# A change to a kernel

A Trainium2 kernel in Tile for eight cores. Each change is traced through the code before it is run; then its result is given, and at the end why.

## The inputs

From the reference program:

~~~python
D_MODEL = 1024
BATCH = 1
SEQ = 512
DEPTH = 2
N_MIXERS = 2
N_MLSTM_LAYERS = (DEPTH + 1) // 2
N_CONV_LAYERS = DEPTH // 2
M_HEADS = 4
M_DV = D_MODEL // M_HEADS
M_DQK = M_DV // 2
M_QK_WIDTH = 2 * M_HEADS * M_DQK
M_V_WIDTH = M_HEADS * M_DV
M_IN_WIDTH = M_QK_WIDTH + M_V_WIDTH + M_V_WIDTH + 2 * M_HEADS
M_CONV_K = 4
M_CHUNK = 64
FGATE_BIAS = 3.0
C_KERNEL = 31
D_FF = 2816
F_CONV_K = 3
EPS = 1e-6
kernel_name = "hybrid_mlstm_conformer_convffn"
_first_inputs = setup_float32
_narrow_inputs = setup_float32
~~~

The reference program's inputs, by name, type and shape, before any split over the cores:

~~~text
x: bfloat16 [1, 512, 1024]
norm_mix: bfloat16 [2, 1024]
norm_ffn: bfloat16 [2, 1024]
norm_final: bfloat16 [1024]
m_w_in: bfloat16 [1, 1024, 3080]
m_conv_w: bfloat16 [1, 4, 1024]
m_conv_b: bfloat16 [1, 1024]
m_b_gates: bfloat16 [1, 8]
m_head_norm: bfloat16 [1, 1024]
m_w_out: bfloat16 [1, 1024, 1024]
c_w_in: bfloat16 [1, 1024, 2048]
c_b_in: bfloat16 [1, 2048]
c_dw_w: bfloat16 [1, 31, 1024]
c_dw_b: bfloat16 [1, 1024]
c_ln_g: bfloat16 [1, 1024]
c_ln_b: bfloat16 [1, 1024]
c_w_out: bfloat16 [1, 1024, 1024]
c_b_out: bfloat16 [1, 1024]
f_w_up: bfloat16 [2, 1024, 5632]
f_conv_w: bfloat16 [2, 3, 5632]
f_conv_b: bfloat16 [2, 5632]
f_w_down: bfloat16 [2, 2816, 1024]
~~~

## The kernel

This version passes the check below. Parts that the changes do not touch are left out, as marked.

~~~python
import math
from concourse import bass, mybir
BF = mybir.dt.bfloat16
F32 = mybir.dt.float32
I16 = mybir.dt.int16
A = mybir.AluOpType
ACT = mybir.ActivationFunctionType
AX = mybir.AxisListType
ALL = ("core_a", "core_b", "hbm")
EPS = 1e-6
D = 1024
KP = (118, 117, 117)
NBANK = 7
NPE = 21
def input_shard_spec():
    return {
        "norm_ffn": (None, ALL),
        "norm_final": (ALL,),
        "m_head_norm": (None, ALL),
        "m_w_out": (None, None, ALL),
        "c_dw_w": (None, None, ALL),
        "c_dw_b": (None, ALL),
# ... lines 23 to 25 left out
        "c_b_out": (None, ALL),
        "f_w_down": (None, None, ALL),
    }
class Lazy:
    def __init__(self, vt, shadow, chain):
        self.vt, self.shadow, self.chain = vt, shadow, chain
    def _with(self, name, *a, **k):
        f = getattr(self.shadow, name)
        return Lazy(self.vt, f(*a, **k), self.chain + [(name, a, k)])
    def __getitem__(self, key):
        return self._with("__getitem__", key)
    def rearrange(self, *a, **k):
        return self._with("rearrange", *a, **k)
    @property
    def shape(self):
        return self.shadow.shape
    @property
    def dtype(self):
        return self.shadow.dtype
    def resolve(self, banks):
        ap = banks[self.vt.bank]
        for name, a, k in self.chain:
            ap = getattr(ap, name)(*a, **k)
        return ap
class VTile:
    def __init__(self):
        self.bank, self.left, self.free_at = None, 0, 0.0
class Op:
    def __init__(self, eng, cost, emits):
        self.eng, self.cost, self.emits = eng, cost, emits
        self.deps, self.succ, self.vts = {}, [], set()
        self.lat, self.bias, self.start, self.end = 0.0, 0.0, None, None
        self.prio = 0.0
        self.send = 0
class Sched:
    XE = 0.17
    def __init__(self, nc, banks, shadow):
        self.nc, self.banks, self.shadow = nc, banks, shadow
        self.ops, self.hist = [], {}
        self.bias = 0.0
        self.grp = None
    def psum(self):
        vt = VTile()
        return Lazy(vt, self.shadow, [])
    def _span(self, ap):
        if isinstance(ap, Lazy):
            return ("ps", id(ap.vt)), 0, 1 << 30
        t = ap.tensor
        isz = 4 if ap.dtype == F32 else 2
        tsz = 4 if t.dtype == F32 else 2
        fs = tsz
        for n in t.shape[1:]:
            fs *= n
        off = ap.offset
        if not isinstance(off, int):
            return t.name, 0, 1 << 30
        lo = (off * isz) % fs
        ext = sum(abs(st) * (n - 1) for st, n in list(ap.ap)[1:])
        return t.name, lo, lo + (ext + 1) * isz
    def _touch(self, op, ap, write):
        if isinstance(ap, Lazy):
            op.vts.add(ap.vt)
        key, lo, hi = self._span(ap)
        h = self.hist.setdefault(key, [])
        for l, r, o, w in h:
            if (w or write) and l < hi and lo < r and o is not op:
                op.deps[o] = True
        if write:
            h[:] = [e for e in h if not (lo <= e[0] and e[1] <= hi and e[2] is not op)]
        h.append((lo, hi, op, write))
    def rec(self, eng, cost, fn, reads, writes):
        op = Op(eng, cost, [fn])
        op.bias = self.bias
        for r in reads:
            self._touch(op, r, False)
        for w in writes:
            self._touch(op, w, True)
        self.ops.append(op)
        return op
    @staticmethod
    def _isap(x):
        return isinstance(x, Lazy) or (hasattr(x, "tensor") and hasattr(x, "ap"))
    def call(self, eng, obj, method, a, k):
        reads, writes = [], []
        for i, x in enumerate(a):
            if self._isap(x):
                (writes if i == 0 else reads).append(x)
        for n, x in k.items():
            if self._isap(x):
                (writes if n in ("out", "accum_out") else reads).append(x)
        cost = self.cost(eng, method, a, k, reads, writes)
        banks = self.banks
        def res(x):
            return x.resolve(banks) if isinstance(x, Lazy) else x
        def fn():
            getattr(obj, method)(*[res(x) for x in a], **{n: res(x) for n, x in k.items()})
        if method == "matmul":
            o = writes[0]
            last = self.grp
            if last and self.ops and self.ops[-1] is last and last.wkey is o.vt and len(last.emits) < 4:
                last.emits.append(fn)
                last.cost += cost
                for r in reads:
                    self._touch(last, r, False)
                last.deps.pop(last, None)
                return last
            op = self.rec(eng, cost, fn, reads, writes)
            op.wkey = o.vt
            self.grp = op
            return op
        return self.rec(eng, cost, fn, reads, writes)
    def cost(self, eng, method, a, k, reads, writes):
        n = 1
        big = max(reads + writes, key=lambda x: self._n(x))
        n = self._n(writes[0])
        if eng == "PE":
            rhs = k["rhs"]
            if rhs.dtype == F32:
                return max(4 * rhs.shape[-1], 450) / 1.95e3
            return max(rhs.shape[-1], 26) / 1.95e3
        if eng == "DVE":
            n = self._n(big) if method in ("tensor_reduce",) else n
            ps = any(isinstance(x, Lazy) for x in reads)
            f32 = any(x.dtype == F32 and self._n(x) > 4 for x in reads)
            if method == "tensor_tensor_scan":
                return 0.06 + 2 * n / 960
            if method == "scalar_tensor_tensor":
                return 0.07 + n / 960 + (0.06 if self._isap(k.get("scalar")) else 0)
            if method == "tensor_tensor":
                return 0.07 + n / 960 * (1 if ps or f32 else 0.5)
            if method == "tensor_reduce":
                return 0.09
            m = 1 if ps else 0.5
            return 0.065 + n / 960 * m + (0.06 if n > 16 and self._isap(k.get("scalar1")) else 0)
        if eng == "ACT":
            c = 0.08 + n / 1400 + (0 if any(isinstance(x, Lazy) for x in reads) else 0.045)
            c += 0.093 * (self._isap(k.get("scale")) + self._isap(k.get("bias")))
            return c + (0.09 if "accum_out" in k else 0)
        if method == "tensor_tensor" and k.get("op") == A.pow:
            return 0.34 + 0.16 * n
        return 0.1 + n * 0.0024
    @staticmethod
    def _n(x):
        n = 1
        for d in x.shape[1:]:
            n *= d
        return n
    def loaded(self, ap, t):
        op = self.rec("LOAD", 0.0, lambda: None, [], [ap])
        op.lat = t
        op.deps.clear()
        return op
    def run(self, dummy):
        ops = self.ops
        for o in ops:
            for d in o.deps:
                d.succ.append(o)
            for vt in o.vts:
                vt.left += 1
        for o in reversed(ops):
            o.prio = o.cost + o.lat + max([s.prio + (self.XE if s.eng != o.eng else 0) for s in o.succ], default=o.bias)
        need = {o: len(o.deps) for o in ops}
        early = {o: 0.0 for o in ops}
        free = {e: 0.0 for e in ("PE", "DVE", "ACT", "Pool", "LOAD", "DMA")}
        free.update(Pool=0.8, ACT=1.6)
        cand = {e: [] for e in free}
        for o in ops:
            if not need[o]:
                cand[o.eng].append(o)
        bank_free = [0.0] * NBANK
        order, left = [], len(ops)
        def bank_time(o):
            t = 0.0
            new = [vt for vt in o.vts if vt.bank is None]
            if new:
                avail = sorted(b for b in bank_free if b is not None)
                if len(avail) < len(new):
                    return None
                t = avail[len(new) - 1]
            return t
        while left:
            best = None
            for e, lst in cand.items():
                pick = None
                t0 = None
                for o in lst:
                    bt = bank_time(o)
                    if bt is None:
                        continue
                    st = max(free[e], early[o], bt)
                    t0 = st if t0 is None else min(t0, st)
                if t0 is None:
                    continue
                for o in lst:
                    bt = bank_time(o)
                    if bt is None:
                        continue
                    st = max(free[e], early[o], bt)
                    if st <= t0 + 0.04 and (pick is None or o.prio > pick[1].prio):
                        pick = (st, o)
                if best is None or pick[0] < best[0]:
                    best = pick
            assert best is not None, "no bank left"
            st, o = best
            cand[o.eng].remove(o)
            for vt in sorted([vt for vt in o.vts if vt.bank is None], key=id):
                b = min((x, i) for i, x in enumerate(bank_free) if x is not None)[1]
                vt.bank = b
                bank_free[b] = None
            o.start = st
            o.end = st + o.cost
            if o.eng != "LOAD":
                free[o.eng] = o.end
            fin = o.end + o.lat
            if o.send:
                d0 = max(o.end + 0.5, free["DMA"])
                free["DMA"] = d0 + o.send / 360e3 + 0.02
                fin = free["DMA"] + 0.5
            for vt in o.vts:
                vt.left -= 1
                if not vt.left:
                    bank_free[vt.bank] = fin + 0.1
            for s in o.succ:
                early[s] = max(early[s], fin + (self.XE if s.eng != o.eng else 0.0))
                need[s] -= 1
                if not need[s]:
                    cand[s.eng].append(s)
            order.append(o)
            left -= 1
        order.sort(key=lambda o: o.start)
        self.order = order
        pe = 1.6
        for o in order:
            if o.eng == "PE":
                gap = o.start - pe
                if pe == 1.6:
                    gap *= 0.6
                if gap > 0.4:
                    for _ in range(int((gap - 0.25) / 0.135)):
                        dummy()
                pe = o.end
            for fn in o.emits:
                fn()
class Eng:
    def __init__(self, sch, name, obj):
        self._s, self._n, self._o = sch, name, obj
    def __getattr__(self, method):
        return lambda *a, **k: self._s.call(self._n, self._o, method, a, k)
def kernel(tc, ins, outs):
    nc = tc.nc
# ... lines 276 to 278 left out
    ):
        banks = [pm.tile([128, 512], F32, name=f"bank{i}") for i in range(NBANK)]
        dum = pm.tile([128, 512], F32, name="dum")
        sch = Sched(nc, [b[:] for b in banks], banks[0][:])
        v, s, g, pe = (Eng(sch, n, o) for n, o in (("DVE", nc.vector), ("ACT", nc.scalar), ("Pool", nc.gpsimd), ("PE", nc.tensor)))
        mm = pe.matmul
        psum = sch.psum
        tiles = {}
        def T(name, shape, dt=F32):
            if name not in tiles:
                tiles[name] = cp.tile(shape, dt, name=name)
            return tiles[name]
        agP = [T(f"agP{h}", [128, 8, 256], BF) for h in range(2)]
# ... lines 292 to 298 left out
        dn = [T(f"dn{l}", [118, 8, 3, 128], BF) for l in range(2)]
        FR = [T(f"FR{l}", [4, 2, 352], BF) for l in range(2)]
        FT = [T(f"FT{l}", [118, 2, 3, 4]) for l in range(2)]
# ... lines 302 to 304 left out
        U = T("U", [128, 542], BF)
# ... lines 306 to 308 left out
        PA = T("PA", [8, 128], BF)
        PB = T("PB", [5, 2, 128], BF)
        PO = T("PO", [4, 128], BF)
        PD = T("PD", [31, 128], BF)
        PC = T("PC", [6, 128], BF)
        bg = T("bg", [128, 8], BF)
        gfin = T("gfin", [128, 128], BF)
# ... lines 316 to 329 left out
        V = T("V", [128, 4, 256], BF)
        kT = T("kT", [128, 512], BF)
        SE = T("SE", [128, 4, 512], BF)
        outq = []
        with tc.collective(replica_groups=[list(range(8))], shared_outs=[b[:] for b in bufs], sems=28) as cc:
            semi = iter(cc.sems)
            def allgather(dst, src, raw=False):
                sem = next(semi)
                def fn():
                    d, r = (dst.bitcast(I16), src.bitcast(I16)) if raw else (dst, src)
                    inc = cc.remote_dma_broadcast_einops(d, r, remote_sem=sem, repeat="R p f -> S p R f")
                    cc.wait_inc(sem, inc, acquire=[dst])
                op = sch.rec("Pool", 0.1, fn, [src], [dst])
                n = 1
                for q in src.shape:
                    n *= q
                op.send = 8 * n * (4 if src.dtype == F32 else 2)
                op.lat = 1.0 + op.send / 360e3
            ET = mybir.EngineType
# ... lines 349 to 358 left out
            nc.vector.tensor_copy(identb[:], identf[:])
            pid = nc.sync.partition_id()
            pida = nc.scalar.partition_id()
            pidv = nc.vector.partition_id()
            pidg = nc.gpsimd.partition_id()
            def load(q, ap, src, t):
                q.dma_start(out=ap, in_=src)
                sch.loaded(ap, t)
            win = ins["m_w_in"][0].rearrange("(k p) c -> p k c", p=128)
            load(nc.scalar, PA[:], ins["norm_mix"][0].rearrange("(k p) -> k p", p=128), 3.5)
            load(nc.scalar, bg[:], ins["m_b_gates"][0:1, :].to_broadcast([128, 8]), 4.5)
            for a in range(4):
                load(nc.sync, x[:, a, :], ins["x"][0, a * 128:(a + 1) * 128, :], 2.9 + 0.77 * a)
            load(nc.sync, wv[:, :, 256:264], win[:, :, 3072:3080], 6.0)
            load(nc.sync, wv[:, :, 0:256], win[:, :, bass.ds((pid // 2) * 256 + 1024, 256)], 7.3)
            hd = (pidg // 2) * 128
            load(nc.gpsimd, PD[:], ins["c_dw_w"][0], 6.0)
            load(nc.gpsimd, PB[0:4], ins["m_conv_w"][0].rearrange("t (u c) -> t u c", u=2)[:, :, bass.ds(hd, 128)], 6.0)
            load(nc.gpsimd, PB[4:5], ins["m_conv_b"][0:1].rearrange("t (u c) -> t u c", u=2)[:, :, bass.ds(hd, 128)], 7.0)
            load(nc.gpsimd, PO[0:1], ins["m_head_norm"][:, :], 7.0)
            load(nc.gpsimd, PO[1:3], ins["norm_ffn"][:, :], 8.0)
            load(nc.gpsimd, PO[3:4], ins["norm_mix"][1:2, bass.ds(pidg * 128, 128)], 8.0)
            nc.gpsimd.affine_select(out=triu[:], in_=triu[:], pattern=[[1, 128]], compare_op=A.is_ge, fill=0.0, base=0, channel_multiplier=-1)
            nc.gpsimd.affine_select(out=maskb[:], in_=maskb[:], pattern=[[1, 128]], compare_op=A.is_ge, fill=1e30, base=0, channel_multiplier=-1)
            load(nc.sync, wq[:, :, 0, :], win[:, :, bass.ds((pid // 2) * 128, 128)], 8.8)
            load(nc.sync, wq[:, :, 1, :], win[:, :, bass.ds((pid // 2) * 128 + 512, 128)], 10.2)
            load(nc.sync, wq[:, :, 2, :], win[:, :, bass.ds(pid * 128 + 2048, 128)], 11.7)
            load(nc.sync, xo[:], ins["x"][0].rearrange("(a p) d -> p a d", p=128)[:, :, bass.ds(pid * 128, 128)], 12.5)
            load(nc.sync, wout[:], ins["m_w_out"][0].rearrange("(k p) c -> p k c", p=128), 14.0)
            def load_ffn(l, t):
                load(nc.sync, FR[l][0:3], ins["f_conv_w"][l].rearrange("t (u c) -> t u c", u=2)[:, :, bass.ds(pid * 352, 352)], t)
                load(nc.sync, FR[l][3:4], ins["f_conv_b"][l:l + 1].rearrange("t (u c) -> t u c", u=2)[:, :, bass.ds(pid * 352, 352)], t)
                wu = ins["f_w_up"][l].rearrange("(k p) (u c) -> p k u c", p=128, u=2)
                for u in range(2):
                    load(nc.sync, up[l][:, :, u, :], wu[:, :, u, bass.ds(pid * 352, 352)], t + 2.2 * u + 2.2)
                wd = ins["f_w_down"][l].rearrange("(r c) d -> c r d", r=8)
                load(nc.sync, dn[l][0:117], wd[0:351].rearrange("(p j) r d -> p r j d", j=3), t + 6.8)
                load(nc.sync, dn[l][117:118, :, 0, :], wd[351:352], t + 6.8)
            load_ffn(0, 15.0)
            load(nc.sync, PC[0:2], ins["c_b_in"][:, :].rearrange("o (u c) -> (o u) c", u=2)[:, bass.ds(pid * 128, 128)], 23.0)
            for i, n in enumerate(("c_dw_b", "c_ln_g", "c_ln_b", "c_b_out")):
                load(nc.sync, PC[2 + i:3 + i], ins[n][:, :], 24.0)
            ci = ins["c_w_in"][0].rearrange("(k p) (u c) -> p k u c", p=128, u=2)
            for u in range(2):
                load(nc.sync, cin[:, :, u, :], ci[:, :, u, bass.ds(pid * 128, 128)], 26.0)
            load(nc.sync, cout[:], ins["c_w_out"][0].rearrange("(k p) c -> p k c", p=128), 27.0)
            load_ffn(1, 28.0)
            load(nc.sync, gfin[:], ins["norm_final"][:].rearrange("(o d) -> o d", o=1).to_broadcast([128, 128]), 36.0)
            def tcols(dst, src, n):
                p = psum()
                mm(p[:, 0:n], lhsT=src, rhs=identb[0:n, 0:n], start=True, stop=True)
                v.tensor_copy(out=dst, in_=p[0:dst.shape[0], 0:n])
            def bcast(col, n):
                p = psum()
                idt = identf if col.dtype == F32 else identb
                for a in range(n):
                    mm(p[:, a * 128:(a + 1) * 128], lhsT=col[:, a:a + 1].to_broadcast([128, 128]), rhs=idt[:], start=True, stop=True)
                return p
            def powmh(out, in_, n):
                g.tensor_tensor(out=out, in0=in_, in1=ndh[:, 0:n], op=A.pow)
# ... lines 419 to 421 left out
            for a in range(4):
                junk = SE[:, 2 * (a % 2):2 * (a % 2) + 2, :].rearrange("p a t -> p (a t)")
                s.activation(out=junk, in_=x[:, a, :], func=ACT.Square, scale=1.0 / 32, accum_out=ssq[:, a:a + 1])
                for kk in range(2):
                    p = psum()
                    for k in range(4):
                        mm(p[:, k * 128:(k + 1) * 128], lhsT=x[:, a, (kk * 4 + k) * 128:(kk * 4 + k + 1) * 128], rhs=identb[:], start=True, stop=True)
                    if not (kk == 1 and a >= 2):
                        v.tensor_tensor(
                            out=hT[:, kk * 4:kk * 4 + 4, 3 + a * 128:3 + (a + 1) * 128],
                            in0=p.rearrange("p (k t) -> p k t", k=4),
                            in1=pa[:, kk * 4:kk * 4 + 4, None].to_broadcast([128, 4, 128]),
                            op=A.mult,
                        )
# ... lines 436 to 454 left out
            GR = T("GR", [128, 4, 8])
# ... lines 456 to 489 left out
            def blocks(h):
                return [(a, max(0, a * 128 - h * 256)) for a in range(2 * h + 2)]
            def expo(h):
                for a, lo in blocks(h):
                    t0 = h * 256 + lo
                    if t0 == a * 128:
                        s.activation(out=E[:, a, t0:t0 + 128], in_=Mm[:, a, :], func=ACT.Exp, scale=-1.0, bias=Al[:, a:a + 1])
                        t0 += 128
                    if t0 < h * 256 + 256:
                        s.activation(out=E[:, a, t0:h * 256 + 256], in_=M[:, t0:h * 256 + 256], func=ACT.Exp, scale=-1.0, bias=Al[:, a:a + 1])
            def qko(h):
                sl = slice(h * 256, h * 256 + 256)
                for i in range(2):
                    p = psum()
                    for k in range(8):
                        mm(p[:, 0:259], lhsT=wq[:, k, i, :], rhs=hT[:, k, h * 256:h * 256 + 259], start=k == 0, stop=k == 7)
                    acc, qs, th = T(f"acc{i}", [128, 256]), T(f"qs{i}", [128, 259]), T(f"th{i}", [128, 256])
                    v.tensor_tensor(out=qs[:], in0=p[:, 0:259], in1=rb0[:, h * 256:h * 256 + 259], op=A.mult)
                    o = i * 5
                    s.activation(out=acc[:], in_=qs[:, 3:259], func=ACT.Identity, scale=pbt[:, o + 3:o + 4], bias=pbt[:, o + 4:o + 5])
                    for t in range(3):
                        v.scalar_tensor_tensor(out=acc[:], in0=qs[:, t:t + 256], scalar=pbt[:, o + t:o + t + 1], in1=acc[:], op0=A.mult, op1=A.add)
                    s.activation(out=th[:], in_=acc[:], func=ACT.Tanh)
                    dst = T(f"q{h}", [128, 256], BF)[:] if i == 0 else kT[:, sl]
                    v.scalar_tensor_tensor(out=dst, in0=th[:], scalar=1.0, in1=acc[:], op0=A.add, op1=A.mult)
                po = psum()
                for k in range(8):
                    mm(po[:, 0:256], lhsT=wq[:, k, 2, :], rhs=hT[:, k, 3 + h * 256:3 + h * 256 + 256], start=k == 0, stop=k == 7)
                os, tho = T("os", [128, 256]), T(f"tho{h}", [128, 256])
                v.tensor_tensor(out=os[:], in0=po[:, 0:256], in1=rb0[:, 3 + h * 256:259 + h * 256], op=A.mult)
                s.activation(out=tho[:], in_=os[:], func=ACT.Tanh, scale=0.5)
            def attn(h):
                q, tho = T(f"q{h}", None), T(f"tho{h}", None)
                bl = blocks(h)
                for a, lo in bl:
                    p = psum()
                    mm(p[:, lo:256], lhsT=kT[:, a * 128:(a + 1) * 128], rhs=q[:, lo:256], start=True, stop=True)
                    v.tensor_tensor(out=SE[:, a, h * 256 + lo:h * 256 + 256], in0=p[:, lo:256], in1=E[:, a, h * 256 + lo:h * 256 + 256], op=A.mult)
                nums, sq = [], []
                for o in range(2):
                    p = psum()
                    for n, (a, lo) in enumerate(bl):
                        mm(p[:, lo:256], lhsT=V[:, a, o * 128:(o + 1) * 128], rhs=SE[:, a, h * 256 + lo:h * 256 + 256], start=n == 0, stop=n == len(bl) - 1, skip_group_check=True)
                    nums.append(p)
                    t = T(f"sq{o}{h}", [128, 256], BF)
                    s.activation(out=t[:], in_=p[:, 0:256], func=ACT.Square)
                    sq.append(t)
                pd = psum()
                for a2 in range(2):
                    a = 2 * h + a2
                    for b in range(a + 1):
                        mm(pd[:, a2:a2 + 1], lhsT=SE[:, b, a * 128:(a + 1) * 128], rhs=onesb[:], start=b == 0, stop=b == a)
                for a2 in range(2):
                    for o in range(2):
                        mm(pd[:, 2 + a2:3 + a2], lhsT=sq[o][:, a2 * 128:(a2 + 1) * 128], rhs=onesb[:], start=o == 0, stop=o == 1)
                dc, mx, rs = T(f"dc{h}", [128, 4]), T(f"mx{h}", [128, 2]), T(f"rs{h}", [128, 2], BF)
                v.tensor_copy(out=dc[:], in_=pd[:, 0:4])
                v.tensor_tensor(out=mx[:], in0=dc[:, 0:2], in1=dc[:, 0:2], op=A.mult)
                v.tensor_tensor(out=mx[:], in0=mx[:], in1=em[:, 2 * h:2 * h + 2], op=A.max)
                v.scalar_tensor_tensor(out=mx[:], in0=mx[:], scalar=256 * EPS, in1=dc[:, 2:4], op0=A.mult, op1=A.add)
                powmh(rs[:], mx[:], 2)
                G, P = T(f"Y{h}", [128, 256]), T(f"P{h}", [128, 256], BF)
                v.scalar_tensor_tensor(out=G[:], in0=tho[:], scalar=1.0, in1=nums[0][:, 0:256], op0=A.add, op1=A.mult)
                pr = bcast(rs, 2)
                v.scalar_tensor_tensor(out=P[:], in0=G[:], scalar=hn8[:, 0:1], in1=pr[:, 0:256], op0=A.mult, op1=A.mult)
                allgather(agP[h][:], P[:])
            def send_x(h, gcol):
                sl = slice(h * 256, h * 256 + 256)
                xg, sq = T(f"xg{h}", [128, 260], BF), T(f"sqx{h}", [128, 256], BF)
                s.activation(out=sq[:], in_=xr[:, sl], func=ACT.Square)
                v.tensor_scalar(out=xg[:, 0:256], in0=xr[:, sl], scalar1=gcol, scalar2=None, op0=A.mult)
                p = psum()
                for a in range(2):
                    mm(p[:, a:a + 1], lhsT=sq[:, a * 128:(a + 1) * 128], rhs=onesb[:], start=True, stop=True)
                v.tensor_copy(out=xg[:, 256:260].bitcast(F32), in_=p[:, 0:2])
                allgather(agX[h][:, :, 2:262], xg[:], raw=True)
            def norm_x(i, h):
                B = agX[h]
                rb = rscale(h)
                if h == 0:
                    v.tensor_copy(out=B[:, :, 0:2], in_=zer[:, 0:16].rearrange("p (k t) -> p k t", k=8))
                else:
                    v.tensor_copy(out=B[:, :, 0:2], in_=halo[i // 2][:])
                for c in range(2):
                    v.tensor_tensor(out=B[:, c * 4:c * 4 + 4, 2:258], in0=B[:, c * 4:c * 4 + 4, 2:258], in1=rb[:, None, :].to_broadcast([128, 4, 256]), op=A.mult)
                if h == 0:
                    v.tensor_copy(out=halo[i // 2][:], in_=B[:, :, 256:258])
            def outproj(h):
                sl = slice(h * 256, h * 256 + 256)
                p = psum()
                for a2 in range(2):
                    a = 2 * h + a2
                    mm(p[:, a2 * 128:(a2 + 1) * 128], lhsT=xo[:, a, :], rhs=identb[:], start=a2 == 0, stop=False, skip_group_check=True)
                for k in range(8):
                    mm(p[:, 0:256], lhsT=wout[:, k, :], rhs=agP[h][:, k, :], start=False, stop=k == 7, skip_group_check=True)
                v.tensor_copy(out=xr[:, sl], in_=p[:, 0:256])
            def ffn_params(l):
                pp = psum()
                for u in range(2):
                    for j in range(3):
                        c = (u * 3 + j) * 4
                        mm(pp[0:KP[j], c:c + 4], lhsT=FR[l][:, u, j::3], rhs=identb[0:4, 0:4], start=True, stop=True)
                v.tensor_scalar(out=FT[l][0:117, 0], in0=pp[0:117, 0:12].rearrange("p (j t) -> p j t", j=3), scalar1=0.5, scalar2=None, op0=A.mult)
                v.tensor_copy(out=FT[l][0:117, 1], in_=pp[0:117, 12:24].rearrange("p (j t) -> p j t", j=3))
                v.tensor_scalar(out=FT[l][96:118, 0, 0], in0=pp[96:118, 0:4], scalar1=0.5, scalar2=None, op0=A.mult)
                v.tensor_copy(out=FT[l][96:118, 1, 0], in_=pp[96:118, 12:16])
            def ffn_up(l, h):
                B = agX[h]
                w = FT[l]
                for j in range(3):
                    n = KP[j]
                    res = []
                    for u in range(2):
                        p = psum()
                        for k in range(8):
                            mm(p[0:n, 0:258], lhsT=up[l][:, k, u, j::3], rhs=B[:, k, 0:258], start=k == 0, stop=k == 7)
                        acc = T(f"facc{u}{h}{j % 2}", [118, 256], F32 if u == 0 else BF)
                        s.activation(out=acc[0:n], in_=p[0:n, 2:258], func=ACT.Identity, scale=w[0:n, u, j, 2:3], bias=w[0:n, u, j, 3:4])
                        for t in range(2):
                            v.scalar_tensor_tensor(out=acc[0:n], in0=p[0:n, t:t + 256], scalar=w[0:n, u, j, t:t + 1], in1=acc[0:n], op0=A.mult, op1=A.add)
                        res.append(acc)
                    th, si, hdn = T(f"fth{h}{j % 2}", [118, 256]), T(f"fsi{h}{j % 2}", [118, 256], BF), T(f"fhd{h}{j}", [118, 256], BF)
                    s.activation(out=th[0:n], in_=res[0][0:n], func=ACT.Tanh)
                    v.scalar_tensor_tensor(out=si[0:n], in0=th[0:n], scalar=1.0, in1=res[0][0:n], op0=A.add, op1=A.mult)
                    v.tensor_tensor(out=hdn[0:n], in0=si[0:n], in1=res[1][0:n], op=A.mult)
                    allgather(agH[h][0:n, j], hdn[0:n])
            def ffn_down0(h):
                sl = slice(h * 256, h * 256 + 256)
                p = psum()
                for j in range(3):
                    for r in range(8):
                        mm(p[:, 0:256], lhsT=dn[0][0:KP[j], r, j, :], rhs=agH[h][0:KP[j], j, r, :], start=j == 0 and r == 0, stop=j == 2 and r == 7)
                v.tensor_tensor(out=xr[:, sl], in0=p[:, 0:256], in1=xr[:, sl], op=A.add)
            pct, pch, lnh = T("pct", [128, 6]), T("pch", [128, 2]), T("lnh", [128, 2])
            def conf_params():
                tcols(pct[:], PC[:], 6)
                v.tensor_scalar(out=pch[:], in0=pct[:, 0:2], scalar1=0.5, scalar2=None, op0=A.mult)
                v.tensor_scalar(out=lnh[:], in0=pct[:, 3:5], scalar1=0.5, scalar2=None, op0=A.mult)
            def rscale(h):
                st, rx, rb = T(f"st{h}", [128, 2]), T(f"rx{h}", [128, 2], BF), T(f"nrb{h}", [128, 256], BF)
                v.tensor_reduce(out=st[:], in_=agX[h][:, :, 258:262].bitcast(F32).rearrange("p r a -> p a r"), op=A.add, axis=AX.X)
                g.tensor_scalar(out=st[:], in0=st[:], scalar1=EPS * D, scalar2=None, op0=A.add)
                powmh(rx[:], st[:], 2)
                p = bcast(rx, 2)
                s.activation(out=rb[:], in_=p[:, 0:256], func=ACT.Copy)
                return rb
            def conf_a(h):
                B = agX[h]
                ps = []
                for u in (1, 0):
                    p = psum()
                    for k in range(8):
                        mm(p[:, 0:256], lhsT=cin[:, k, u, :], rhs=B[:, k, 2:258], start=k == 0, stop=k == 7)
                    ps.append(p)
                rb = rscale(h)
                th, a1 = T(f"cth{h}", [128, 256]), T(f"a1{h}", [128, 256])
                v.tensor_tensor(out=th[:], in0=ps[0][:, 0:256], in1=rb[:], op=A.mult)
                s.activation(out=th[:], in_=th[:], func=ACT.Tanh, scale=0.5, bias=pch[:, 1:2])
                v.tensor_tensor(out=a1[:], in0=ps[1][:, 0:256], in1=rb[:], op=A.mult)
                v.tensor_scalar(out=a1[:], in0=a1[:], scalar1=0.5, scalar2=pch[:, 0:1], op0=A.mult, op1=A.add)
                v.scalar_tensor_tensor(out=U[:, 30 + h * 256:286 + h * 256], in0=th[:], scalar=1.0, in1=a1[:], op0=A.add, op1=A.mult)
            def conf_b(h):
                Y, Yb = T(f"Y{h}", [128, 256]), T(f"Yb{h}", [128, 256], BF)
                p = psum()
                for t in range(NPE):
                    mm(p[:, 0:256], lhsT=diag[:, t, :], rhs=U[:, h * 256 + t:h * 256 + t + 256], start=t == 0, stop=t == NPE - 1)
                s.activation(out=Y[:], in_=U[:, h * 256 + NPE:h * 256 + NPE + 256], func=ACT.Identity, scale=dwt[:, NPE:NPE + 1], bias=pct[:, 2:3])
                for t in range(NPE + 1, 31):
                    v.scalar_tensor_tensor(out=Y[:], in0=U[:, h * 256 + t:h * 256 + t + 256], scalar=dwt[:, t:t + 1], in1=Y[:], op0=A.mult, op1=A.add)
                v.tensor_tensor(out=Y[:], in0=p[:, 0:256], in1=Y[:], op=A.add)
                sq, sc = T(f"sqx{h}", [128, 256], BF), T(f"sc{h}", [128, 4])
                s.activation(out=sq[:], in_=Y[:], func=ACT.Square)
                v.tensor_copy(out=Yb[:], in_=Y[:])
                pd = psum()
                for a in range(2):
                    mm(pd[:, a:a + 1], lhsT=Yb[:, a * 128:(a + 1) * 128], rhs=onesb[:], start=True, stop=True)
                for a in range(2):
                    mm(pd[:, 2 + a:3 + a], lhsT=sq[:, a * 128:(a + 1) * 128], rhs=onesb[:], start=True, stop=True)
                v.tensor_scalar(out=sc[:], in0=pd[:, 0:4], scalar1=1.0 / D, scalar2=None, op0=A.mult)
                allgather(agS[h][:], sc[:])
            def conf_c(h):
                Y = T(f"Y{h}", None)
                st, va, nm = T(f"stc{h}", [128, 4]), T(f"va{h}", [128, 2]), T(f"nm{h}", [128, 2])
                rc = T(f"rc{h}", [128, 6], BF)
                v.tensor_reduce(out=st[:], in_=agS[h][:].rearrange("p r a -> p a r"), op=A.add, axis=AX.X)
                v.scalar_tensor_tensor(out=va[:], in0=st[:, 0:2], scalar=-1.0, in1=st[:, 0:2], op0=A.mult, op1=A.mult)
                v.tensor_tensor(out=va[:], in0=va[:], in1=st[:, 2:4], op=A.add)
                v.tensor_scalar(out=va[:], in0=va[:], scalar1=EPS, scalar2=EPS, op0=A.add, op1=A.max)
                powmh(rc[:, 0:2], va[:], 2)
                v.scalar_tensor_tensor(out=nm[:], in0=st[:, 0:2], scalar=-1.0, in1=rc[:, 0:2], op0=A.mult, op1=A.mult)
                v.tensor_copy(out=rc[:, 2:4], in_=nm[:])
                v.tensor_tensor(out=rc[:, 4:6], in0=nm[:], in1=rc[:, 2:4], op=A.subtract)
                p = bcast(rc, 2)
                p2 = psum()
                for a in range(2):
                    for i in range(2):
                        c = 2 + 2 * i + a
                        mm(p2[:, a * 128:(a + 1) * 128], lhsT=rc[:, c:c + 1].to_broadcast([128, 128]), rhs=identb[:], start=i == 0, stop=i == 1)
                zz, th, z = T(f"a1{h}", None), T(f"cth{h}", None), T(f"z{h}", [128, 256], BF)
                v.tensor_tensor(out=zz[:], in0=Y[:], in1=p[:, 0:256], op=A.mult)
                v.tensor_tensor(out=zz[:], in0=zz[:], in1=p2[:, 0:256], op=A.add)
                s.activation(out=th[:], in_=zz[:], func=ACT.Tanh, scale=lnh[:, 0:1], bias=lnh[:, 1:2])
                v.tensor_scalar(out=zz[:], in0=zz[:], scalar1=lnh[:, 0:1], scalar2=lnh[:, 1:2], op0=A.mult, op1=A.add)
                v.scalar_tensor_tensor(out=z[:], in0=th[:], scalar=1.0, in1=zz[:], op0=A.add, op1=A.mult)
                allgather(agZ[h][:], z[:])
            def conf_d(h):
                sl = slice(h * 256, h * 256 + 256)
                p = psum()
                for k in range(8):
                    mm(p[:, 0:256], lhsT=cout[:, k, :], rhs=agZ[h][:, k, :], start=k == 0, stop=k == 7)
                v.scalar_tensor_tensor(out=xr[:, sl], in0=p[:, 0:256], scalar=pct[:, 5:6], in1=xr[:, sl], op0=A.add, op1=A.add)
            def final(h):
                F = agF[h][:].rearrange("p r (a f) -> p r a f", a=2)
                for a in range(2):
                    xf, st = T(f"xf{h}{a}", [128, 130], BF), T(f"stf{h}{a}", [128, 1])
                    t0 = a * 128
                    p = psum()
                    mm(p[:, 0:128], lhsT=xr[:, h * 256 + t0:h * 256 + t0 + 128], rhs=identf[:], start=True, stop=False)
                    for j in range(3):
                        for r in range(8):
                            mm(p[:, 0:128], lhsT=agH[h][0:KP[j], j, r, t0:t0 + 128], rhs=dn[1][0:KP[j], r, j, :], start=False, stop=j == 2 and r == 7)
                    sq = T(f"sqf{h}{a}", [128, 128], BF)
                    s.activation(out=sq[:], in_=p[:, 0:128], func=ACT.Square, accum_out=st[:])
                    v.scalar_tensor_tensor(out=xf[:, 0:128], in0=p[:, 0:128], scalar=32.0, in1=gfin[:], op0=A.mult, op1=A.mult)
                    v.tensor_copy(out=xf[:, 128:130].bitcast(F32), in_=st[:])
                    allgather(F[:, :, a, :], xf[:], raw=True)
                    st2, rf = T(f"ste{h}{a}", [128, 1]), T(f"rf{h}{a}", [128, 1])
                    v.tensor_reduce(out=st2[:], in_=F[:, :, a, 128:130].bitcast(F32).rearrange("p r o -> p o r"), op=A.add, axis=AX.X)
                    g.tensor_scalar(out=st2[:], in0=st2[:], scalar1=EPS * D, scalar2=None, op0=A.add)
                    powmh(rf[:], st2[:], 1)
                    O = x[:, h * 2 + a, :]
                    sch.bias = 8.0 * (1 - h) + 2.0 * (1 - a)
                    v.tensor_scalar(out=O.rearrange("p (r d) -> p r d", r=8), in0=F[:, :, a, 0:128], scalar1=rf[:], scalar2=None, op0=A.mult)
                    outq.append((h * 2 + a, O))
            qko(0)
            expo(0)
            qko(1)
            expo(1)
            ffn_params(0)
            conf_params()
            ffn_params(1)
            for h in range(2):
                attn(h)
                outproj(h)
                send_x(h, g32[:, 0:1])
                norm_x(0, h)
                ffn_up(0, h)
                ffn_down0(h)
                send_x(h, g32[:, 2:3])
                conf_a(h)
                conf_b(h)
                conf_c(h)
                conf_d(h)
                send_x(h, g32[:, 1:2])
                norm_x(2, h)
                ffn_up(1, h)
                final(h)
            def dummy():
                nc.tensor.matmul(dum[:, 0:256], lhsT=zer[:, 0:128], rhs=zer[:, 0:256], start=True, stop=True)
            sch.run(dummy)
            order.__exit__(None, None, None)
        for a, O in outq:
            nc.sync.dma_start(out=outs[0][0, a * 128:(a + 1) * 128, :], in_=O)
~~~

## The check

Each version is built for the chip and then run in the instruction-level simulator with its race detector on. The run must end, and the outputs must be finite and agree with the reference within bounds. A version can fail by a data race, a semaphore race, a deadlock, NaN or inf, wrong values, a read of memory that it has not written, or a refusal by the build. The simulator fills memory that was never written with NaN and refuses most reads of bytes that still belong to an earlier tile. Tile gives a tile its slot at its first write; tiles of one tag take their slots in the order in which the code first writes them, while other ready work may be reordered; a deadlock over slots is found when the kernel is built.

## Change 1, to the kernel above

~~~diff
--- before.py
+++ after.py
@@ -1,4 +1,5 @@
 import math
+import random
 from concourse import bass, mybir
 BF = mybir.dt.bfloat16
 F32 = mybir.dt.float32
@@ -49,13 +50,14 @@
         return ap
 class VTile:
     def __init__(self):
-        self.bank, self.left, self.free_at = None, 0, 0.0
+        self.bank, self.left, self.users = None, 0, 0
 class Op:
     def __init__(self, eng, cost, emits):
         self.eng, self.cost, self.emits = eng, cost, emits
         self.deps, self.succ, self.vts = {}, [], set()
         self.lat, self.bias, self.start, self.end = 0.0, 0.0, None, None
-        self.prio = 0.0
+        self.prio = self.path = 0.0
+        self.group, self.tanh = "", False
         self.send = 0
 class Sched:
     XE = 0.17
@@ -64,6 +66,7 @@
         self.ops, self.hist = [], {}
         self.bias = 0.0
         self.grp = None
+        self.group = ""
     def psum(self):
         vt = VTile()
         return Lazy(vt, self.shadow, [])
@@ -96,6 +99,7 @@
     def rec(self, eng, cost, fn, reads, writes):
         op = Op(eng, cost, [fn])
         op.bias = self.bias
+        op.group = self.group
         for r in reads:
             self._touch(op, r, False)
         for w in writes:
@@ -133,7 +137,9 @@
             op.wkey = o.vt
             self.grp = op
             return op
-        return self.rec(eng, cost, fn, reads, writes)
+        op = self.rec(eng, cost, fn, reads, writes)
+        op.tanh = k.get("func") == ACT.Tanh
+        return op
     def cost(self, eng, method, a, k, reads, writes):
         n = 1
         big = max(reads + writes, key=lambda x: self._n(x))
@@ -175,87 +181,106 @@
         op.lat = t
         op.deps.clear()
         return op
-    def run(self, dummy):
-        ops = self.ops
-        for o in ops:
+    def prepare(self):
+        for o in self.ops:
             for d in o.deps:
                 d.succ.append(o)
             for vt in o.vts:
-                vt.left += 1
-        for o in reversed(ops):
-            o.prio = o.cost + o.lat + max([s.prio + (self.XE if s.eng != o.eng else 0) for s in o.succ], default=o.bias)
-        need = {o: len(o.deps) for o in ops}
-        early = {o: 0.0 for o in ops}
-        free = {e: 0.0 for e in ("PE", "DVE", "ACT", "Pool", "LOAD", "DMA")}
-        free.update(Pool=0.8, ACT=1.6)
+                vt.users += 1
+        for o in reversed(self.ops):
+            o.path = o.cost + o.lat + max([s.path + (self.XE if s.eng != o.eng else 0) for s in o.succ], default=o.bias)
+    def simulate(self, off, best_end=1e9):
+        ops = self.ops
+        for o in ops:
+            o.prio = o.path + off.get(o.group, 0.0)
+            o.need, o.early = len(o.deps), 0.0
+            for vt in o.vts:
+                vt.bank, vt.left = None, vt.users
+        free = {"PE": 0.0, "DVE": 0.0, "ACT": 1.6, "Pool": 0.8, "LOAD": 0.0}
+        dma = 28.0
         cand = {e: [] for e in free}
         for o in ops:
-            if not need[o]:
+            if not o.need:
                 cand[o.eng].append(o)
         bank_free = [0.0] * NBANK
-        order, left = [], len(ops)
-        def bank_time(o):
-            t = 0.0
-            new = [vt for vt in o.vts if vt.bank is None]
-            if new:
-                avail = sorted(b for b in bank_free if b is not None)
-                if len(avail) < len(new):
-                    return None
-                t = avail[len(new) - 1]
-            return t
-        while left:
+        order, end, table = [], 0.0, False
+        for _ in range(len(ops)):
+            avail = [b for b in bank_free if b is not None]
+            bt0 = min(avail) if avail else None
             best = None
             for e, lst in cand.items():
+                t0, sts = 1e9, []
+                fe = free[e]
+                for o in lst:
+                    st = o.early if o.early > fe else fe
+                    if e == "PE" and any(vt.bank is None for vt in o.vts):
+                        if bt0 is None:
+                            continue
+                        if bt0 > st:
+                            st = bt0
+                    if st < t0:
+                        t0 = st
+                    sts.append((st, o))
                 pick = None
-                t0 = None
-                for o in lst:
-                    bt = bank_time(o)
-                    if bt is None:
-                        continue
-                    st = max(free[e], early[o], bt)
-                    t0 = st if t0 is None else min(t0, st)
-                if t0 is None:
-                    continue
-                for o in lst:
-                    bt = bank_time(o)
-                    if bt is None:
-                        continue
-                    st = max(free[e], early[o], bt)
+                for st, o in sts:
                     if st <= t0 + 0.04 and (pick is None or o.prio > pick[1].prio):
                         pick = (st, o)
-                if best is None or pick[0] < best[0]:
+                if pick and (best is None or pick[0] < best[0]):
                     best = pick
-            assert best is not None, "no bank left"
+            if best is None:
+                return None
             st, o = best
             cand[o.eng].remove(o)
-            for vt in sorted([vt for vt in o.vts if vt.bank is None], key=id):
-                b = min((x, i) for i, x in enumerate(bank_free) if x is not None)[1]
-                vt.bank = b
-                bank_free[b] = None
+            for vt in o.vts:
+                if vt.bank is None:
+                    b = min((x, i) for i, x in enumerate(bank_free) if x is not None)[1]
+                    vt.bank = b
+                    bank_free[b] = None
             o.start = st
             o.end = st + o.cost
+            if o.tanh and not table:
+                table = True
+                o.end += 1.28
             if o.eng != "LOAD":
                 free[o.eng] = o.end
             fin = o.end + o.lat
             if o.send:
-                d0 = max(o.end + 0.5, free["DMA"])
-                free["DMA"] = d0 + o.send / 360e3 + 0.02
-                fin = free["DMA"] + 0.5
+                dma = max(o.end + 0.25, dma) + o.send / 360e3 + 0.02
+                fin = dma + 0.4
+            elif o.eng != "LOAD":
+                end = max(end, o.end)
+                if end > best_end:
+                    return None
             for vt in o.vts:
                 vt.left -= 1
                 if not vt.left:
                     bank_free[vt.bank] = fin + 0.1
             for s in o.succ:
-                early[s] = max(early[s], fin + (self.XE if s.eng != o.eng else 0.0))
-                need[s] -= 1
-                if not need[s]:
+                e = fin + (self.XE if s.eng != o.eng else 0.0)
+                if e > s.early:
+                    s.early = e
+                s.need -= 1
+                if not s.need:
                     cand[s.eng].append(s)
             order.append(o)
-            left -= 1
-        order.sort(key=lambda o: o.start)
-        self.order = order
+        return end
+    def search(self, rounds):
+        rng = random.Random(1)
+        groups = sorted({o.group for o in self.ops})
+        best_off, best = {}, self.simulate({})
+        assert best is not None, "no bank left"
+        for _ in range(rounds):
+            off = dict(best_off)
+            for g in rng.sample(groups, rng.choice((1, 1, 2, 3, 6))):
+                off[g] = off.get(g, 0.0) + rng.gauss(0, 5)
+            end = self.simulate(off, best)
+            if end is not None and end < best:
+                best_off, best = off, end
+        assert self.simulate(best_off) == best
+        return best
+    def issue(self, dummy):
         pe = 1.6
-        for o in order:
+        for o in sorted(self.ops, key=lambda o: o.start):
             if o.eng == "PE":
                 gap = o.start - pe
                 if pe == 1.6:
@@ -385,15 +410,27 @@
             load(nc.sync, wq[:, :, 2, :], win[:, :, bass.ds(pid * 128 + 2048, 128)], 11.7)
             load(nc.sync, xo[:], ins["x"][0].rearrange("(a p) d -> p a d", p=128)[:, :, bass.ds(pid * 128, 128)], 12.5)
             load(nc.sync, wout[:], ins["m_w_out"][0].rearrange("(k p) c -> p k c", p=128), 14.0)
+            def load_down(l, load, *a):
+                wd = ins["f_w_down"][l].rearrange("(r c) d -> c r d", r=8)
+                q, t = a
+                load(q, dn[l][0:117], wd[0:351].rearrange("(p j) r d -> p r j d", j=3), t)
+                load(q, dn[l][117:118, :, 0, :], wd[351:352], t)
+            def late_loads():
+                v.tensor_copy(out=dn[1][0:1, 0, 0, 0:2], in_=agP[1][0:1, 0, 0:2])
+                v.tensor_copy(out=gfin[0:1, 0:2], in_=agP[1][0:1, 0, 0:2])
+                def late(q, ap, src, t):
+                    op = sch.rec("LOAD", 0.06, lambda: q.dma_start(out=ap, in_=src), [], [ap])
+                    op.lat = t
+                load_down(1, late, nc.sync, 5.0)
+                late(nc.sync, gfin[:], ins["norm_final"][:].rearrange("(o d) -> o d", o=1).to_broadcast([128, 128]), 5.0)
             def load_ffn(l, t):
                 load(nc.sync, FR[l][0:3], ins["f_conv_w"][l].rearrange("t (u c) -> t u c", u=2)[:, :, bass.ds(pid * 352, 352)], t)
                 load(nc.sync, FR[l][3:4], ins["f_conv_b"][l:l + 1].rearrange("t (u c) -> t u c", u=2)[:, :, bass.ds(pid * 352, 352)], t)
                 wu = ins["f_w_up"][l].rearrange("(k p) (u c) -> p k u c", p=128, u=2)
                 for u in range(2):
                     load(nc.sync, up[l][:, :, u, :], wu[:, :, u, bass.ds(pid * 352, 352)], t + 2.2 * u + 2.2)
-                wd = ins["f_w_down"][l].rearrange("(r c) d -> c r d", r=8)
-                load(nc.sync, dn[l][0:117], wd[0:351].rearrange("(p j) r d -> p r j d", j=3), t + 6.8)
-                load(nc.sync, dn[l][117:118, :, 0, :], wd[351:352], t + 6.8)
+                if l == 0:
+                    load_down(l, load, nc.sync, t + 6.8)
             load_ffn(0, 15.0)
             load(nc.sync, PC[0:2], ins["c_b_in"][:, :].rearrange("o (u c) -> (o u) c", u=2)[:, bass.ds(pid * 128, 128)], 23.0)
             for i, n in enumerate(("c_dw_b", "c_ln_g", "c_ln_b", "c_b_out")):
@@ -403,7 +440,6 @@
                 load(nc.sync, cin[:, :, u, :], ci[:, :, u, bass.ds(pid * 128, 128)], 26.0)
             load(nc.sync, cout[:], ins["c_w_out"][0].rearrange("(k p) c -> p k c", p=128), 27.0)
             load_ffn(1, 28.0)
-            load(nc.sync, gfin[:], ins["norm_final"][:].rearrange("(o d) -> o d", o=1).to_broadcast([128, 128]), 36.0)
             def tcols(dst, src, n):
                 p = psum()
                 mm(p[:, 0:n], lhsT=src, rhs=identb[0:n, 0:n], start=True, stop=True)
@@ -596,9 +632,11 @@
             def ffn_up(l, h):
                 B = agX[h]
                 w = FT[l]
+                base = sch.group
                 for j in range(3):
                     n = KP[j]
                     res = []
+                    sch.group = f"{base}.{j}"
                     for u in range(2):
                         p = psum()
                         for k in range(8):
@@ -700,7 +738,9 @@
                 v.scalar_tensor_tensor(out=xr[:, sl], in0=p[:, 0:256], scalar=pct[:, 5:6], in1=xr[:, sl], op0=A.add, op1=A.add)
             def final(h):
                 F = agF[h][:].rearrange("p r (a f) -> p r a f", a=2)
+                base = sch.group
                 for a in range(2):
+                    sch.group = f"{base}.{a}"
                     xf, st = T(f"xf{h}{a}", [128, 130], BF), T(f"stf{h}{a}", [128, 1])
                     t0 = a * 128
                     p = psum()
@@ -721,32 +761,41 @@
                     sch.bias = 8.0 * (1 - h) + 2.0 * (1 - a)
                     v.tensor_scalar(out=O.rearrange("p (r d) -> p r d", r=8), in0=F[:, :, a, 0:128], scalar1=rf[:], scalar2=None, op0=A.mult)
                     outq.append((h * 2 + a, O))
-            qko(0)
-            expo(0)
-            qko(1)
-            expo(1)
-            ffn_params(0)
-            conf_params()
-            ffn_params(1)
+            def stage(name, fn, *a):
+                sch.group = name
+                fn(*a)
             for h in range(2):
-                attn(h)
-                outproj(h)
-                send_x(h, g32[:, 0:1])
-                norm_x(0, h)
-                ffn_up(0, h)
-                ffn_down0(h)
-                send_x(h, g32[:, 2:3])
-                conf_a(h)
-                conf_b(h)
-                conf_c(h)
-                conf_d(h)
-                send_x(h, g32[:, 1:2])
-                norm_x(2, h)
-                ffn_up(1, h)
-                final(h)
+                stage(f"qko{h}", qko, h)
+                stage(f"expo{h}", expo, h)
+            stage("par", ffn_params, 0)
+            stage("par", conf_params)
+            stage("par", ffn_params, 1)
+            for h in range(2):
+                stage(f"attn{h}", attn, h)
+            stage("late", late_loads)
+            for h in range(2):
+                for n, fn, a in (
+                    ("out", outproj, (h,)),
+                    ("x0", send_x, (h, g32[:, 0:1])),
+                    ("n0", norm_x, (0, h)),
+                    ("up0", ffn_up, (0, h)),
+                    ("dn0", ffn_down0, (h,)),
+                    ("x1", send_x, (h, g32[:, 2:3])),
+                    ("ca", conf_a, (h,)),
+                    ("cb", conf_b, (h,)),
+                    ("cc", conf_c, (h,)),
+                    ("cd", conf_d, (h,)),
+                    ("x2", send_x, (h, g32[:, 1:2])),
+                    ("n2", norm_x, (2, h)),
+                    ("up1", ffn_up, (1, h)),
+                    ("fin", final, (h,)),
+                ):
+                    stage(f"{n}{h}", fn, *a)
             def dummy():
                 nc.tensor.matmul(dum[:, 0:256], lhsT=zer[:, 0:128], rhs=zer[:, 0:256], start=True, stop=True)
-            sch.run(dummy)
+            sch.prepare()
+            sch.search(150)
+            sch.issue(dummy)
             order.__exit__(None, None, None)
         for a, O in outq:
             nc.sync.dma_start(out=outs[0][0, a * 128:(a + 1) * 128, :], in_=O)
~~~

### Trace

1. The diff, in order.
- `import random`; `VTile` gains `users`; `Op` gains `path`, `group`, `tanh`; `rec` and `call` fill them.
- `run` becomes `prepare`, `simulate`, `search`, `issue`: this decides banks 0 to 6 and the emission order.
- `load_down` and `late_loads`: `dn[1]` and `gfin` are loaded late on SP, after two DVE copies from `agP[1]`.
- The early loads of `dn[1]` and `gfin` go.
- `ffn_up` and `final` set `sch.group`.
- The stage list records `attn(1)` ahead of `outproj(0)`.
- `sch.run` becomes prepare, `search(150)`, issue.

2. Can emission break a dependency? `issue` walks `sorted(self.ops, key=lambda o: o.start)`, and the sort is stable over recording order. A successor has start >= `fin`, and `fin` >= the producer's start. On a tie (zero-cost `loaded` ops) recording order decides, and every dependency is recorded earlier: a merged matmul joins only when `self.ops[-1] is last`. Emission is therefore topological on every schedule, whatever offsets the search draws.

3. Can a bank be shared by two live accumulators? `simulate` resets `vt.bank, vt.left = None, vt.users`. The first op of a group takes the earliest bank and sets `bank_free[b] = None`; the last user sets it to `fin + 0.1`. The next owner has `bt0` folded into its start, so it is emitted after the last reader. The bank test now runs only for `e == "PE"`. Is a virtual tile ever first touched elsewhere? Each printed `psum()` is followed by `mm` into it, and its readers depend on that op. A PE op carries one virtual tile, so one bank suffices. Accumulation within a bank also keeps its order: `_span` of a Lazy covers the whole tile, so two matmul ops on one tile are serialised.

4. Does the search leave a stale assignment? A rejected trial may return None halfway with banks partly set. After the loop, `assert self.simulate(best_off) == best` replays the winner without cut-off. Succ lists, candidate lists and constants are the same in each call, so the floats repeat and the final starts and banks are complete. Could `self.simulate({})` return None, so that "no bank left" fires? That needs all seven banks held while only bankless PE ops are ready. `conf_a` holds two and needs one for `bcast`; `attn` holds two `nums` and `pd` and then needs one. Both halves colliding would reach about six plus a request. This cannot be totalled by hand for every instant, and remains a small residue.

5. The late loads. `v.tensor_copy(out=dn[1][0:1, 0, 0, 0:2], in_=agP[1][0:1, 0, 0:2])` is bf16 [1,2] to [1,2], SBUF, partition 0: legal for VectorE. Is `agP[1]` filled by then? Both `attn` stages precede "late", and the allgather there writes `agP[1][:]`, so the copy depends on it. `late` does not clear deps: the load of `dn[1][0:117]`, span 0 to 6144 bytes, overlaps the copy at bytes 0 to 4 and waits for it. The second load, partition 117, overlaps the first and is ordered behind it. `final` reads `dn[1][0:KP[j], r, j, :]`, so its matmuls follow both.

6. Are all bytes read by `final` written? For j=0, KP is 118: partitions 0 to 116 from the first load, 117 from `dn[l][117:118, :, 0, :]`. For j=1 and 2, KP is 117. `gfin` is copied at [0:1,0:2] and then loaded over 128 x 128 before `final` multiplies by it. For layer 0 `load_down(l, load, nc.sync, t + 6.8)` unpacks to the same two transfers as before. Nothing is missing.

7. Does SP stall others? Once a late DMA waits for the DVE copy, only the other late loads and output stores follow on SP in the printed code. The copy waits for the gather on Pool; the gather needs no later SP work. No cycle is formed.

8. Moving `attn(1)` ahead of the h=0 chain. It reads `q1`, `tho1`, `kT`, `V`, `E`, `em`, all of which precede it. Its tiles `sq01`, `sq11`, `dc1`, `mx1`, `rs1`, `Y1`, `P1` carry h. `Y1` is created with a shape here, before `conf_c` asks for `T("Y1", None)`. `norm_x(0, 0)` still records `halo[0]` before `norm_x(0, 1)`, and `U` keeps its order.

9. Semaphores: 2 for P, 6 for X, 12 for H, 2 for S, 2 for Z, 4 for F make 28, equal to `sems=28`. Each is used once. The schedule is built once from a fixed seed with no core id in it, so each core's Pool gathers in the same sequence, and step 2 excludes a wait on something emitted behind it.

10. Cross-core reuse: `agX[0]` is gathered three times. Can a peer's second send land before this core's `halo` copy of `B[:, :, 256:258]` has read? The peer needs this core's three `agH[0]` pieces, which depend on the matmul reads of B but not on the halo copy. Only queue position protects that copy. It is ready on DVE when the second norm multiply ends. The last `hdn` needs six passes of 8 x 258 columns, 6.3 µs of PE time, with ACT and DVE work after them. The list scheduler takes a ready DVE op whenever the engine would idle, and the first FFN op on DVE is over a microsecond away. VectorE is strict FIFO by the Trainium skill's PSUM page, so a copy queued ahead of `hdn` starts ahead. Only an unbroken run of higher-priority DVE work for several microseconds would reverse it, which is unlikely though the random offsets do not forbid it.

11. Other reuse: the main `agX` reads (matmuls, and the statistics in `rscale`) feed the sends that peers must receive first. `agH[h]` is rewritten by layer 1 only after peers hold this core's x1, which follows `ffn_down0`. The new read of `agP[1]` meets no later printed write under that name. Whether `agZ` shares those bytes lies in left-out lines 292 to 298 and is not guessed at.

12. Weighing. No certain fault follows from the printed lines. The residues are the halo copy's queue position (a possible data race) and the bank assert. The riskiest new access is the late load over `dn[1]`, closed by `sch.rec("LOAD", 0.06, ..., [], [ap])` keeping its deps, with `final` reading afterwards. The forecast is a pass.

Verdict before the run: it passes the check (chance of passing: 77 in 100).

### Result

The version passed the check.

## Why change 1 passed

A near version read memory that it had not written, or went out of bounds:

~~~text
concourse.bass_interp.WorkerFailure: Worker process crashed during simulation: 1 (exit code 1), 2 (exit code 1), 8 (exit code 1)
Worker 1 raised RuntimeError: Attempt to read data for sbuf tensor dn1_123 (id: 21) accessed memory that's uninitialized
(The other workers' errors are in this exception's `raised`, and on stderr.)
~~~

From that version to this one:

~~~diff
--- before.py
+++ after.py
@@ -417,9 +417,11 @@
                 load(q, dn[l][117:118, :, 0, :], wd[351:352], t)
             def late_loads():
+                v.tensor_copy(out=dn[1][0:1, 0, 0, 0:2], in_=agP[1][0:1, 0, 0:2])
+                v.tensor_copy(out=gfin[0:1, 0:2], in_=agP[1][0:1, 0, 0:2])
                 def late(q, ap, src, t):
-                    op = sch.rec("ACT", 0.06, lambda: q.dma_start(out=ap, in_=src), [agP[1][:]], [ap])
+                    op = sch.rec("LOAD", 0.06, lambda: q.dma_start(out=ap, in_=src), [], [ap])
                     op.lat = t
-                load_down(1, late, nc.scalar, 5.0)
-                late(nc.scalar, gfin[:], ins["norm_final"][:].rearrange("(o d) -> o d", o=1).to_broadcast([128, 128]), 5.0)
+                load_down(1, late, nc.sync, 5.0)
+                late(nc.sync, gfin[:], ins["norm_final"][:].rearrange("(o d) -> o d", o=1).to_broadcast([128, 128]), 5.0)
             def load_ffn(l, t):
                 load(nc.sync, FR[l][0:3], ins["f_conv_w"][l].rearrange("t (u c) -> t u c", u=2)[:, :, bass.ds(pid * 352, 352)], t)
@@ -770,6 +772,8 @@
             stage("par", ffn_params, 1)
             for h in range(2):
+                stage(f"attn{h}", attn, h)
+            stage("late", late_loads)
+            for h in range(2):
                 for n, fn, a in (
-                    ("attn", attn, (h,)),
                     ("out", outproj, (h,)),
                     ("x0", send_x, (h, g32[:, 0:1])),
@@ -788,7 +792,4 @@
                 ):
                     stage(f"{n}{h}", fn, *a)
-                    if n == "attn" and h == 1:
-                        sch.group = "late"
-                        late_loads()
             def dummy():
                 nc.tensor.matmul(dum[:, 0:256], lhsT=zer[:, 0:128], rhs=zer[:, 0:256], start=True, stop=True)
~~~

The easiest place to break is the late load of `dn[1]`. `_touch` links an operation only to accesses recorded before it, and `issue` emits in the order `prepare` and `simulate` derive from those links. So the load must be recorded ahead of every `final`. In this version `stage("late", late_loads)` stands after both `attn` stages and before the loop that holds `("fin", final, (h,))`. `final(0)` and `final(1)` therefore read `dn[1]` as successors of the two loads, and `gfin` likewise.

The near version called `late_loads()` inside that loop, under `if n == "attn" and h == 1`, after all of h = 0 had been recorded, `final(0)` included. Its matmuls with `rhs=dn[1][0:KP[j], r, j, :]` found no writer; the load was instead made to wait for them as a later writer. The message names `dn1_123` as uninitialized; the reader is likely a matmul of `final(0)`, since no instruction is printed. No search offset could mend this, because priorities never reverse a link.

The `tensor_copy` lines from `agP[1]` and the move to `nc.sync` set when and where the loads issue; they do not settle this read. The first kernel was safe because `load` issued these DMAs before `sch.run`. The deciding rule comes from the code.

On a chip. No chip run of this version is shown, and a pass in the simulator leaves that open.

The trace in hindsight. Steps 5 and 8 decided it: both `attn` stages ahead of "late", and `final`'s matmuls after both loads. They reach the real cause, though that `final(0)` must be recorded after the load is only implied.

Step 4 is false in "`attn` holds two `nums` and `pd` and then needs one": `bcast(rs, 2)` depends on `dc`, the last reader of `pd`, and on the Square of `nums[1]`, so of those three only `nums[0]` can still be held then. Its "about six" was a guess; the build passing settles that "no bank left" did not fire.

Step 10's halo doubt: no race was reported on this schedule. Step 11 left `agZ` to unprinted lines. Step 1 is wrong that `rec` and `call` fill all the new fields: they set `group` and `tanh`, while `prepare` sets `users` and `path`; nothing in the verdict turns on it.

To carry over. When a load is moved into a recorder that links only to earlier-recorded accesses, check that it is recorded before the first reader of every loop trip, here `final(0)` as well as `final(1)`.
